# A change to a kernel

A Trainium2 kernel in raw Bass. Each change is traced through the code before it is run; then its result is given, and at the end why.

## The inputs

From the reference program:

~~~python
D_MODEL = 1024
BATCH = 1
SEQ = 256
DEPTH = 2
N_A_LAYERS = DEPTH // 2
N_B_LAYERS = DEPTH - N_A_LAYERS
D_FF = 2816
EPS = 1e-6
NEG = -1e30
M_HEADS = 8
M_DV = D_MODEL // M_HEADS
M_DQK = M_DV // 2
M_CHUNK = 64
N_QH = 16
N_KVH = 4
HEAD_DIM = 64
CMP_BLOCK = 32
CMP_STRIDE = 16
CMP_HIDDEN = 256
SEL_BLOCK = 64
SEL_TOPK = 16
WINDOW = 512
Q_BLOCK = 64
FORCE_SCORE = 1e4
N_MIXERS = 4
BLOCK_Q = 128
LN_EPS = 1e-5
RMS_EPS = 1e-6
DN_ALPHA = (2 * DEPTH) ** 0.25
DN_BETA = (8 * DEPTH) ** -0.25
ROPE_THETA = 500000.0
ROPE_FRACTION = 4
FOX_HEADS = 8
FOX_HEAD_DIM = D_MODEL // FOX_HEADS
DSA_HEADS = 8
DSA_HEAD_DIM = D_MODEL // DSA_HEADS
DSA_ROPE_DIM = DSA_HEAD_DIM // ROPE_FRACTION
DSA_NOPE_DIM = DSA_HEAD_DIM - DSA_ROPE_DIM
DSA_KV_RANK = 128
IDX_HEADS = 8
IDX_DIM = 64
IDX_ROPE_DIM = IDX_DIM // ROPE_FRACTION
TOPK_MAX = 256
RWKV_HEAD_DIM = 64
RWKV_HEADS = D_MODEL // RWKV_HEAD_DIM
RWKV_DECAY_LORA = 64
RWKV_AAA_LORA = 64
RWKV_GN_EPS = 64e-5
RET_HEADS = 4
def setup_inputs(seed=0):
    out = dict(first_inputs(seed))
    for name, value in second_inputs(seed + 1).items():
        if name != "x":
            out[name + "_2"] = value
    return out
def setup_inputs(seed=0):
    import zlib
    import numpy as np
    out = dict(_drawn_inputs(seed))
    spreads = {}
    factors = {'ffn_norm': 2.954,
     'a_g_head': 5.048,
     'kv_norm': 8.0,
     'cmp_pe': 8.0,
     'k_norm': 8.0,
     'b_q_norm': 8.0,
     'dsa_kv_norm_g_2': 8.0}
    for name, (base, spread) in spreads.items():
        noise = np.random.default_rng([zlib.crc32(name.encode()), seed]).standard_normal(out[name].shape)
        drawn = base * np.exp(spread * noise) if base else spread * noise
        out[name] = jnp.asarray(drawn.astype(out[name].dtype))
    for name, factor in factors.items():
        out[name] = (out[name] * factor).astype(out[name].dtype)
    return out
~~~

## The kernel

This version passes the check below. Parts that the changes do not touch are left out, as marked.

~~~python
from contextlib import ExitStack
import numpy as np
import concourse.bass as bass
from concourse import mybir
F32 = mybir.dt.float32
F32R = mybir.dt.float32r
U32 = mybir.dt.uint32
I32 = mybir.dt.int32
ALU = mybir.AluOpType
ACT = mybir.ActivationFunctionType
AX = mybir.AxisListType.X
P = 128
D = 1024
T = 256
KT = D // P
NT = T // P
# ... lines 17 to 19 left out
EPS = 1e-6
LN_EPS = 1e-5
ALPHA = (2 * 2) ** 0.25
BIG = 1e30
# ... lines 24 to 27 left out
QH, KVH, HD = 16, 4, 64
NCMP = 15
C_ID = 0
C_CAUS = 128
C_CMASK = C_CAUS + 256
C_CKEEP = C_CMASK + 64
# ... lines 34 to 71 left out
def program(nc, a, out):
    A_CHUNK, B_CHUNK = "A", "B"
    stages = {
        "mlstm": (a["a_w_in"][0], [(A_CHUNK, 2048, 272), (A_CHUNK, 2320, 384), (A_CHUNK, 2704, 384),
                                   (A_CHUNK, 1024, 512), (A_CHUNK, 1536, 512), (B_CHUNK, 0, 512), (B_CHUNK, 512, 512)]),
        "kv": (a["kv_w"], [(A_CHUNK, 0, 512), (A_CHUNK, 512, 512), (A_CHUNK, 1024, 512)]),
        "nsa": (a["b_w_in"][0], [(A_CHUNK, 0, 512), (A_CHUNK, 512, 512), (A_CHUNK, 1024, 48)]),
        "fox": (a["fox_w_in_2"], [(A_CHUNK, 2736, 344), (A_CHUNK, 2048, 344), (A_CHUNK, 2392, 344), (B_CHUNK, 3080, 512),
# ... lines 80 to 88 left out
    first_piece, first_chunk, pieces = {}, {}, []
    n_chunks = 0
    for name in order:
        first_piece[name] = len(pieces)
        first_chunk[name] = n_chunks
        if name.startswith("ffn"):
            pieces += [None] * (3 * NI + (4 if name == "ffn2" else 0))
        elif name in outs:
            pieces += out_pieces(outs[name])
        else:
# ... lines 99 to 105 stand in the diff
            return ctx.enter_context(nc.sbuf_tensor(name, shape, dt))
        def sem(name):
            return ctx.enter_context(nc.semaphore(name))
        PS = ctx.enter_context(nc.psum_tensor("PS", [P, 8, 512], F32))
# ... lines 110 to 114 left out
        XH = sb("XH", [P, KT, T], F32R)
        XL = sb("XL", [P, KT, T], F32R)
        xs_at = (nc.sbuf_base + 31) // 32 * 32
        xs = sb("xs", [P, NT, D])
        gh_at = (nc.sbuf_base + 31) // 32 * 32
        GH = sb("GH", [P, 2, T], F32R)
# ... lines 121 to 127 left out
        scr = sb("scr", [P, 1024])
        con = sb("con", [P, C_ALL])
        par = sb("par", [P, P])
        qgain = sb("qgain", [P, 1])
        w2s = sb("w2s", [P, 2, 2, HD])
        bif = sb("bif", [HEADS, 3])
        ss = sb("ss", [P, 32])
# ... lines 135 to 137 left out
        rr = sb("rr", [P, 32])
        lns = sb("lns", [P, 8])
        sn = sb("sn", [P, 2])
        rn = sb("rn", [P, 2])
        ri = sb("ri", [P, 2])
        r2 = sb("r2", [P, 2])
        nmin = sb("nmin", [P, 96])
        zsum = sb("zsum", [P, 96])
        rz = sb("rz", [P, 96])
        n_cm = sb("n_cm", [P, 3 * 32])
# ... lines 148 to 154 left out
        ident = con[:, C_ID:C_ID + P]
        caus = con[:, C_CAUS:C_CAUS + 256]
        zcol = con[:, C_CAUS:C_CAUS + 1]
        cmask = con[:, C_CMASK:C_CMASK + 64].rearrange("p (t n) -> p t n", t=NT)
        ckeep = con[:, C_CKEEP:C_CKEEP + 64].rearrange("p (t n) -> p t n", t=NT)
# ... lines 160 to 176 left out
        KTS, VTS, KB, VB, v_k, v_kd, v_cd, v_ct, v_sc, v_scT = carve(
            0, 2 * KVH * T, 2 * NT * T, KVH * 64, 2 * KVH * P, 1024, 2048, 2048, 2048, 256, 256)
        KTS = KTS.rearrange("p (b h t) -> p b h t", b=2, h=KVH)
        VTS = VTS.rearrange("p (b t d) -> p b t d", b=2, t=NT)
        KB = KB.rearrange("p (h n) -> p h n", h=KVH)
        VB = VB.rearrange("p (h k n) -> p h k n", h=KVH, k=2)
# ... lines 183 to 194 left out
        MIX = AW - 4096
        t_S, t_PT = carve(MIX, 2048, 2048)
        wide = t_S
# ... lines 198 to 206 left out
        t_S = t_S.rearrange("p (b j s) -> p b j s", b=2, j=4)
        t_PT = t_PT.rearrange("p (b s j t) -> p b s j t", b=2, s=2, j=4)
        n_qT, n_gt, n_cs, n_cpT = carve(keep, 2048, 96, 1024, 1024)
        n_qT = n_qT.rearrange("p (k t) -> p k t", k=KT)
        n_gt = n_gt.rearrange("p (t c) -> p t c", t=NT)
        n_cs = n_cs.rearrange("p (t h n) -> p t h n", t=NT, h=QH)
        n_cpT = n_cpT.rearrange("p (t g q) -> p t g q", t=NT, g=KVH)
# ... lines 214 to 240 left out
        lo_done = sem("lo_done")
        used = sem("used")
# ... lines 243 to 246 left out
        root_out = sem("root_out")
# ... lines 248 to 264 left out
        chunk_act = sem("chunk_act")
        chunk_dve = sem("chunk_dve")
# ... lines 267 to 270 left out
        by_act = sem("by_act")
# ... lines 272 to 278 left out
        s_ready = sem("s_ready")
        masked = sem("masked")
        expd = sem("expd")
        scaled = sem("scaled")
        pt_ps = sem("pt_ps")
        pt_act = sem("pt_act")
        pt_dve = sem("pt_dve")
        pv_done = sem("pv_done")
        z_raw = sem("z_raw")
        z_hi = sem("z_hi")
        z_ready = sem("z_ready")
        cs_ps = sem("cs_ps")
        cs_neg = sem("cs_neg")
# ... lines 292 to 297 stand in the diff
        ol_ready = sem("ol_ready")
# ... lines 299 to 305 stand in the diff
        gains = {"ffn0": R_FFN, "ffn1": R_FFN + 8, "ffn2": R_FFN + 16, "ffn3": R_FFN + 24, "mlstm": R_MIX,
                 "nsa": R_MIX + 8, "kv": R_KV, "mlstm_out": R_HEAD}
# ... lines 308 to 333 left out
        for_act_names = ["abs0", "block0", "block1", "abs1", "ln00", "ln01", "ln10", "ln11"]
        for_act_no = {name: k + 1 for k, name in enumerate(for_act_names)}
# ... lines 336 to 346 stand in the diff
        in_ffn2 = ("ct0", "ct1", "ct2", "ct3", "kt0", "kt1", "kt2", "kt3", "c0", "c0T", "kcmp", "kcmpT", "c1", "c1T", "vcmp")
# ... lines 348 to 351 left out
        def chunk_end(stage, c):
            return first_piece[stage] + sum(2 if n * KT > PIECE else 1 for _, _, n in stages[stage][1][:c + 1])
# ... lines 354 to 364 left out
            return 3 * i + 4 + inserted(f, i + 2) if i < NI - 1 else 3 * i + 2 + inserted(f, NI)
# ... lines 366 to 373 stand in the diff
            return c0 + skip - 2064, n - skip, skip
# ... lines 375 to 382 left out
        def place(j, w):
            return 512 * (j % 2) + w * (j // 2)
        index_parts = [(0, (0, 2, 4, 6)), (0, (1, 3, 5, 7)), (1, (0, 2)), (1, (4, 6)), (1, (1, 3)), (1, (5, 7))]
        def second_tiles(u):
            return sum(unit_t[:u + 1])
        O_ps = PS[:, 6:8, :].rearrange("p b (k t) -> p (b k) t", t=P)
# ... lines 389 to 485 left out
        def _(pe):
# ... lines 487 to 491 left out
            def product(o, terms, start, stop):
                for i, (xh, xl, wh, wl) in enumerate(terms):
                    mm(o, xl, wh, start=start and i == 0, stop=False, skip_group_check=True)
                    mm(o, xh, wl, start=False, stop=False, skip_group_check=True)
                for i, (xh, _, wh, _) in enumerate(reversed(terms)):
                    last = mm(o, xh, wh, start=False, stop=stop and i == len(terms) - 1, skip_group_check=True)
                return last
# ... lines 499 to 512 left out
            def first_products(o, name, t, banks, los=(0, 0)):
                for i, (w, ks) in enumerate(banks):
                    if los[i]:
                        pe.wait_ge(lo_done, los[i])
                    pe.wait_ge(turned_hi, 4 * turns.index(name) + 2 * t + w + 1)
                    for j, (k, wh, wl) in enumerate(ks):
                        xh = XH[:, k, t * P:t * P + P]
                        mm(o, xh, wl, start=i == 0 and j == 0, stop=False, skip_group_check=True)
                        mm(o, xh, wh, start=False, stop=False, skip_group_check=True)
            def last_products(o, name, t, w, ks, stop):
                for j, (k, wh, _) in enumerate(ks):
                    pe.wait_ge(x_ready, x_at(name, t, k))
                    last = mm(o, XL[:, k, t * P:t * P + P], wh, start=False, stop=stop and j == len(ks) - 1,
                              skip_group_check=True)
                return last
# ... lines 528 to 675 left out
            def parts_n(p, k, n):
                return (whi[:, p % SLOTS, 0:k * n].rearrange("p (k n) -> p k n", k=k),
                        wlo[:, p % SLOTS, 0:k * n].rearrange("p (k n) -> p k n", k=k))
# ... lines 679 to 705 left out
            def side(name):
# ... lines 707 to 709 left out
                    pe.wait_ge(side_act, looks(back, "act"))
# ... lines 711 to 756 stand in the diff
                    t, g = i // 2, i % 2
                    w = P * (t + 1)
                    if t:
                        pe.wait_ge(masked, 4 * (u0 + 2))
                        pe.wait_ge(chunk_dve, first_chunk[stage] + len(stages[stage][1]))
                    for j in range(4):
                        at = score_at(i, j)
                        last = scores(score_bank(i)[:, at:at + w], t, g, 0, j, w)
                    last.then_inc(s_ready, 1)
                def turn_p(i):
# ... lines 767 to 777 left out
                def value(i):
                    u, t, g = u0 + i, i // 2, i % 2
                    pe.wait_ge(pt_act, u + 1)
                    if t:
                        pe.wait_ge(pt_dve, second_tiles(u))
                    values(t, g, 0, t_PT[:, u % 2, :, :, :]).then_inc(pv_done, 1)
# ... lines 784 to 811 left out
                def values(t, g, b, PT):
                    for j in range(4):
                        for s in range(t + 1):
                            last = mm(O_ps[:, 4 * g + j, :], V(s, 4 * g + j), PT[:, s, j, :],
                                      start=s == 0, stop=s == t, skip_group_check=True)
                    return last
# ... lines 818 to 921 left out
            def compressing(i, t):
# ... lines 923 to 930 left out
                elif (i, t) == (6, 0):
                    o = side("kcmp")
                    for k in range(2):
                        last = mm(o[:, 0:HD], v_scT[:, k, :], w2s[:, 0, k, :], start=k == 0, stop=k == 1,
                                  skip_group_check=True)
                    last.then_inc(side_ps, 1)
                elif (i, t) == (7, 0):
                    o = side("kcmpT")
                    pe.wait_ge(side_src, src_no["kcmpT"])
                    tr(o[:, 0:P], v_kc, ident).then_inc(side_ps, 1)
# ... lines 941 to 944 left out
                elif (i, t) == (9, 0):
                    o = side("vcmp")
                    for g in range(KVH):
                        for k in range(2):
                            last = mm(o[:, g * HD:g * HD + HD], v_rep[:, k, g, :, :],
# ... lines 950 to 996 stand in the diff
            chunk("fox", 1)
            pe.wait_ge(chunk_act, first_chunk["fox"] + 1)
            pe.wait_ge(chunk_dve, first_chunk["fox"] + 1)
# ... lines 1000 to 1072 left out
            def index_products(i):
                t, heads = index_parts[i]
                o, w = side(f"idx{i}"), P * (t + 1)
                for j, hh in enumerate(heads):
                    half = slice(64 * (hh % 2), 64 * (hh % 2) + 64)
                    last = mm(o[:, j * w:j * w + w], d_qiT[half, hh // 2, t * P:t * P + P], d_kiT[half, 0:w],
                              start=True, stop=True, skip_group_check=True)
                last.then_inc(side_ps, 1)
# ... lines 1081 to 1087 stand in the diff
                for k in (2 * j, 2 * j + 1):
                    for t in range(NT):
                        last = tr(PS[:, q_bank[j], (k % 2) * T + t * P:(k % 2) * T + t * P + P],
                                  xs[:, t, k * P:k * P + P], ident)
                last.then_inc(q_ps, 1)
            for i in range(4, 6):
                index_products(i)
            pe.wait_ge(qT_act, 4)
            pe.wait_ge(qT_dve, 4)
# ... lines 1097 to 1117 left out
        def _(act):
# ... lines 1119 to 1121 left out
            def link(ins):
                steps[0] += 1
                ins.then_inc(act_step, 1)
                act.wait_ge(act_step, steps[0])
# ... lines 1126 to 1128 left out
            def split_to(p_end):
                for p in range(split[0], min(p_end, NP)):
                    hi(p, pieces[p][1] if pieces[p] else PIECE)
                split[0] = max(split[0], min(p_end, NP))
# ... lines 1133 to 1164 left out
                def exps(t, i):
                    if t == 0:
                        act.wait_ge(a_ready, n0 + i + 1)
                    else:
                        act.wait_ge(used, p0 + in_piece(f, i) + 2)
                    A(ffe[:, t, :], PS[:, 4 + t, 0:FC], ACT.Sigmoid, scale=rn[:, t:t + 1]).then_inc(exp_done, 1)
# ... lines 1171 to 1192 left out
            def even_bank(stage, c):
                split_to(min(chunk_end(stage, c) + AHEAD, first_piece["dsa_out"] + (4 if c == 5 else 1))
                         if stage == "dsa" else chunk_end(stage, c) + AHEAD)
                act.wait_ge(chunk_ps, first_chunk[stage] + c + 1)
                return bank_of(stage, c, 0)
            def side(name):
                act.wait_ge(side_ps, made(side_no[name]))
# ... lines 1200 to 1224 stand in the diff
                    c = 4 * u + j
                    act.wait_ge(masked, c + 1)
                    A(t_S[:, u % 2, j, 0:w], t_S[:, u % 2, j, 0:w], ACT.Exp, scale=-1.0, bias=nmin[:, c:c + 1],
                      accum_out=zsum[:, c:c + 1]).then_inc(expd, 1)
            def first_of_pt(stage, i):
                u = unit0[stage] + i
                act.wait_ge(pt_ps, u + 1)
                A(t_PT[:, u % 2, 0, :, :].rearrange("p j t -> p (j t)"), PS[:, 4 + i if i < 2 else 4, :], ACT.Copy)\
                    .then_inc(pt_act, 1)
            def z_parts(stage):
                def finish(t, _):
                    act.wait_ge(z_raw, 2 * (zstage[stage] - 1) + t + 1)
                    A(XH[:, :, t * P:t * P + P], z_mix, ACT.Copy).then_inc(z_hi, 1)
# ... lines 1238 to 1330 left out
            def compressing(i, t):
# ... lines 1332 to 1350 left out
                elif (i, t) == (8, 1):
                    o = side("c1T")
                    for k in range(2):
                        src = o[:, k * P:k * P + P].rearrange("p (g n) -> p g n", g=KVH)
                        last = A(v_rep[:, k, :, :, :], src.unsqueeze(2).to_broadcast([P, KVH, 4, 32]), ACT.Copy)
# ... lines 1356 to 1382 stand in the diff
            o = even_bank("fox", 0)
            A(f_f[:, 0, :], o[:, 336:344], ACT.Copy)
            A(f_v[:, 0, 688:1024], o[:, 0:336], ACT.Copy).then_inc(chunk_act, 1)
            o = even_bank("fox", 1)
            A(f_v[:, 0, 0:344], o[:, 0:344], ACT.Copy).then_inc(chunk_act, 1)
            def silu_sigmoid(stage, c, m):
                o = even_bank(stage, c)
                A(f_gate[:, m:m + 2, :], two(o), ACT.Sigmoid)
                act.wait_ge(used, chunk_end(stage, c))
# ... lines 1392 to 1488 left out
        def _(dve):
# ... lines 1490 to 1492 left out
            def link(ins):
                steps[0] += 1
                ins.then_inc(dve_step, 1)
                dve.wait_ge(dve_step, steps[0])
# ... lines 1497 to 1500 left out
            def split_to(p_end):
                for p in range(split[0], min(p_end, NP)):
                    lo(p, pieces[p][1] if pieces[p] else PIECE)
                split[0] = max(split[0], min(p_end, NP))
# ... lines 1505 to 1518 left out
            def mean_square(w, n, eps, of=ss):
                link(V.tensor_scalar(rv[:, 0:w], of[:, 0:w], 1.0 / n, eps, ALU.mult, ALU.add))
# ... lines 1521 to 1541 left out
            def two(x):
                return x.rearrange("p (m t) -> p m t", m=2)
# ... lines 1544 to 1607 left out
            def odd_bank(stage, c):
                split_to(chunk_end(stage, c) + AHEAD)
                dve.wait_ge(used, chunk_end(stage, c))
                return bank_of(stage, c, 1)
# ... lines 1612 to 1656 stand in the diff
                                           1.0, BIG * 4, ALU.add, ALU.min, nmin[:, 4 * u + j:4 * u + j + 1])\
                        .then_inc(masked, 1)
            def scale_four(stage, i):
                u, w = unit0[stage] + i, P * (i // 2 + 1)
                dve.wait_ge(expd, 4 * u + 4)
                link(V.reciprocal(rz[:, 4 * u:4 * u + 4], zsum[:, 4 * u:4 * u + 4]))
                for j in range(4):
                    V.tensor_scalar(t_S[:, u % 2, j, 0:w], t_S[:, u % 2, j, 0:w], rz[:, 4 * u + j:4 * u + j + 1],
                                    None, ALU.mult).then_inc(scaled, 1)
# ... lines 1666 to 1669 left out
            def low_of_z(stage, t, z):
                dve.wait_ge(z_hi, 2 * zstage[stage] + t + 1)
                V.tensor_tensor(XL[:, :, t * P:t * P + P], z, XH[:, :, t * P:t * P + P].bitcast(F32), ALU.subtract)\
                    .then_inc(z_ready, 1)
# ... lines 1674 to 1864 left out
            def compressing(i, t):
# ... lines 1866 to 1913 left out
                elif (i, t) == (9, 0):
                    o = side("vcmp")
                    for j in range(4):
                        q = slice(32 * j, 32 * j + 32)
                        last = V.tensor_copy(VB[q, :, j // 2, HD * (j % 2):HD * (j % 2) + HD],
# ... lines 1919 to 1971 stand in the diff
            o = odd_bank("fox", 0)
            V.tensor_copy(f_f[:, 1, :], o[:, 336:344])
            V.tensor_copy(f_v[:, 1, 688:1024], o[:, 0:336]).then_inc(chunk_dve, 1)
            o = odd_bank("fox", 1)
            V.tensor_copy(f_v[:, 1, 0:344], o[:, 0:344]).then_inc(chunk_dve, 1)
            def silu_gate(stage, c, m):
                if stage == "fox":
                    split_to(chunk_end(stage, c) + AHEAD)
                dve.wait_ge(chunk_act, first_chunk[stage] + c + 1)
# ... lines 1981 to 2091 left out
            V.tensor_copy(xs[:, 1, 512:1024], bank_of("dsa", 3, 1)).then_inc(chunk_dve, 1)
# ... lines 2093 to 2170 left out
def kernel(**inputs):
# ... lines 2172 to 2182 left out
    args["con"] = nc.dram_tensor("con_dram", arr.shape, F32, kind="ExternalInput").ap()
# ... lines 2184 to 2187 left out
~~~

## The check

Each version is built for the chip and then run in the instruction-level simulator with its race detector on. The run must end, and the outputs must be finite and agree with the reference within bounds. A version can fail by a data race, a semaphore race, a deadlock, NaN or inf, wrong values, a read of memory that it has not written, or a refusal by the build. The simulator fills memory that was never written with NaN and refuses most reads of bytes that still belong to an earlier tile.

## Change 1, to the kernel above

~~~diff
--- before.py
+++ after.py
@@ -99,7 +99,7 @@
             w, chunks = stages[name]
             for _, c0, n in chunks:
                 pieces += chunk_pieces(w, c0, n)
-            n_chunks += len(chunks)
+            n_chunks += 0 if name == "nsa" else len(chunks)
     NP = len(pieces)
     with ExitStack() as ctx:
         def sb(name, shape, dt=F32):
@@ -292,6 +292,17 @@
         cs_exp = sem("cs_exp")
         q_norm = sem("q_norm")
         q_ps = sem("q_ps")
+        n_ps = sem("n_ps")
+        n_in = sem("n_in")
+        n_const = sem("n_const")
+        n_score = sem("n_score")
+        n_least = sem("n_least")
+        n_exp = sem("n_exp")
+        n_scaled = sem("n_scaled")
+        n_turned = sem("n_turned")
+        n_pt_act = sem("n_pt_act")
+        n_pt_dve = sem("n_pt_dve")
+        n_sum = sem("n_sum")
         qT_act = sem("qT_act")
         qT_dve = sem("qT_dve")
         for_act = sem("for_act")
@@ -299,7 +310,7 @@
         uv_done = sem("uv_done")
         idx_acc = sem("idx_acc")
         out_sent = sem("out_sent")
-        roots = ["ffn0", "mlstm", "head", "ffn1", "kv", "keys", "kcmp", "nsa", "q", "ffn3", "ln00", "ln01", "ckv",
+        roots = ["ffn0", "mlstm", "head", "ffn1", "kv", "keys", "kcmp", "nsa", "q0", "q1", "ffn3", "ln00", "ln01", "ckv",
                  "ln10", "ln11"]
         norms = ["ffn0", "mlstm", "ffn1", "kv", "nsa", "ffn3"]
         turns = ["ffn0", "mlstm", "mlstm_out", "ffn1", "kv", "ffn2", "nsa", "ffn3", "fox", "dsa"]
@@ -336,11 +347,8 @@
         by_act_names = ["log0", "og", "fh0", "c0", "fh1", "c1", "gates", "log1", "ln00", "ln01", "ln10", "ln11"]
         by_act_no = {name: k + 1 for k, name in enumerate(by_act_names)}
         src_no = {name: k + 1 for k, name in enumerate(sources)}
-        unit0 = {"nsa": 0, "fox": 16, "dsa": 20}
-        units = {"nsa": [(t, g, b) for t in range(NT) for g in range(KVH) for b in range(2)],
-                 "fox": [(t, g, 0) for t in range(NT) for g in range(2)],
-                 "dsa": [(t, g, 0) for t in range(NT) for g in range(2)]}
-        unit_t = [t for st in ("nsa", "fox", "dsa") for t, _, _ in units[st]]
+        unit0 = {"fox": 0, "dsa": 4}
+        unit_t = [0, 0, 1, 1] * 2
         zstage = {"nsa": 0, "fox": 1, "dsa": 2}
         def looks(k, who):
             return sum(1 for _, w in sides[:k + 1] if w == who)
@@ -366,8 +374,25 @@
         def turn_bank(name, t, w):
             if name == "mlstm_out":
                 return 4 + 2 * t + w
-            return w if t and name != "dsa" else 6 + w
+            return w if t and name not in ("nsa", "dsa") else 6 + w
         q_bank = (0, 1, 4, 5)
+        n_units = [(0, g, None) for g in range(KVH)] + [(1, g, b) for g in range(KVH) for b in range(2)]
+        n_ident, n_later = GH[:, 0, 0:P], GH[:, 0, P:2 * P]
+        def n_bank(t, c):
+            return ((4, 5, 0), (1, 2, 3))[t][c]
+        def n_rows(k):
+            return (8, P) if k < KVH else (4, T)
+        def n_cols(k):
+            at = 8 * k if k < KVH else 4 * k + 4 * KVH
+            return slice(at, at + n_rows(k)[0])
+        def n_slot(k, b, j):
+            return 4 * (j % 2) + 2 * b + j // 2 if k < KVH else 2 * (j % 2) + j // 2
+        def n_score_banks(k):
+            n, w = n_rows(k)
+            return PS[:, 2 * (k % 2):2 * (k % 2) + 2, :].rearrange("p b n -> p (b n)").rearrange("p (j s) -> p j s", j=n)
+        def n_weights(k):
+            n, w = n_rows(k)
+            return wide[:, 1024 * (k % 2):1024 * (k % 2) + 1024].rearrange("p (j s) -> p j s", j=n)
         def og_part(c):
             _, c0, n = stages["mlstm"][1][c]
             skip = 16 if c0 == 2048 else 0
@@ -711,46 +736,6 @@
                 if back >= 0 and looks(back, "dve"):
                     pe.wait_ge(side_dve, looks(back, "dve"))
                 return side_bank(name)
-            def attend(stage, scores, values, finish=None):
-                todo, u0 = units[stage], unit0[stage]
-                def score(i):
-                    t, g, b = todo[i]
-                    u, w = u0 + i, P * (todo[i][0] + 1)
-                    if i >= 2:
-                        pe.wait_ge(masked, 4 * (u - 1))
-                    bank = PS[:, 2 * (u % 2):2 * (u % 2) + 2, :].rearrange("p b n -> p (b n)")
-                    for j in range(4):
-                        last = scores(bank[:, place(j, w):place(j, w) + w], t, g, b, j, w)
-                    last.then_inc(s_ready, 1)
-                def turn_p(i):
-                    u, t = u0 + i, todo[i][0]
-                    pe.wait_ge(scaled, 4 * (u + 1))
-                    if u:
-                        pe.wait_ge(pt_act, u)
-                    if second_tiles(u - 1) and u:
-                        pe.wait_ge(pt_dve, second_tiles(u - 1))
-                    for s in range(t + 1):
-                        for j in range(4):
-                            last = tr(PS[:, 4 + s, j * P:j * P + P], t_S[:, u % 2, j, s * P:s * P + P], ident)
-                    last.then_inc(pt_ps, 1)
-                def value(i):
-                    u, (t, g, b) = u0 + i, todo[i]
-                    pe.wait_ge(pt_act, u + 1)
-                    if t:
-                        pe.wait_ge(pt_dve, second_tiles(u))
-                    if i and todo[i - 1][0] != t:
-                        if finish:
-                            finish(0)
-                        pe.wait_ge(z_ready, 2 * zstage[stage] + 1)
-                    values(t, g, b, t_PT[:, u % 2, :, :, :]).then_inc(pv_done, 1)
-                score(0)
-                for i in range(len(todo)):
-                    if i + 1 < len(todo):
-                        score(i + 1)
-                    if i:
-                        value(i - 1)
-                    turn_p(i)
-                value(len(todo) - 1)
             def attend_four(stage, scores, values, fill, uv=None):
                 u0, name = unit0[stage], f"{stage}_out"
                 def score(i):
@@ -950,47 +935,142 @@
                                       w2s[:, 1, k, :], start=k == 0, stop=k == 1, skip_group_check=True)
                     last.then_inc(side_ps, 1)
             ffn(2, compressing)
-            for c in range(3):
-                chunk("nsa", c)
-            pe.wait_ge(q_norm, 1)
-            for j in range(4):
-                for k in (2 * j, 2 * j + 1):
-                    for t in range(NT):
-                        last = tr(PS[:, 4 + j, (k % 2) * T + t * P:(k % 2) * T + t * P + P],
-                                  xs[:, t, k * P:k * P + P], ident)
+            def n_chunk(t, c):
+                n, end = stages["nsa"][1][c][2], chunk_end("nsa", c)
+                o = PS[:, n_bank(t, c), 0:n]
+                if t == 0:
+                    pe.wait_ge(lo_done, end)
+                if c == 0:
+                    banks = []
+                    for w in range(2):
+                        wh, wl = parts_n(end - 2 + w, 4, n)
+                        banks.append((w, [(4 * w + k, wh[:, k, :], wl[:, k, :]) for k in range(4)]))
+                    first_products(o, "nsa", t, banks)
+                    for w, ks in banks:
+                        last = last_products(o, "nsa", t, w, ks, w == 1)
+                        if t == 1:
+                            last.then_inc(used, 1)
+                else:
+                    ps = [(end - 2, 4), (end - 1, 4)] if c == 1 else [(end - 1, 8)]
+                    for i, (p, kn) in enumerate(ps):
+                        wh, wl = parts_n(p, kn, n)
+                        last = product(o, [(XH[:, kn * i + k, t * P:t * P + P], XL[:, kn * i + k, t * P:t * P + P],
+                                            wh[:, k, :], wl[:, k, :]) for k in range(kn)],
+                                       start=i == 0, stop=i == len(ps) - 1)
+                        if t == 1:
+                            last.then_inc(used, 1)
+                if t == 0:
+                    last.then_inc(n_ps, 1)
+            def q_turned(t, half, bank):
+                for k in range(4):
+                    kk = 4 * half + k
+                    last = tr(PS[:, bank, k * P:k * P + P], xs[:, t, kk * P:kk * P + P], ident)
                 last.then_inc(q_ps, 1)
-            pe.wait_ge(qT_act, 2)
-            pe.wait_ge(qT_dve, 2)
-            for t in range(NT):
+            def cmp_scores(t, bank):
                 for k in range(KT):
-                    last = mm(PS[:, t, 64 * k:64 * k + 64], n_qT[:, k, t * P:t * P + P], KB[:, k // 2, :],
+                    last = mm(PS[:, bank, 64 * k:64 * k + 64], n_qT[:, k, t * P:t * P + P], KB[:, k // 2, :],
                               start=True, stop=True, skip_group_check=True)
                 last.then_inc(cs_ps, 1)
-            def turn_cmp():
-                pe.wait_ge(cs_neg, 2)
-                for t in range(NT):
-                    for g in range(KVH):
-                        last = tr(PS[:, 4 + t, g * P:g * P + P], n_cs[:, t, 4 * g:4 * g + 4, :], ident)
-                    last.then_inc(cs_ps, 1)
-                pe.wait_ge(cs_exp, 2)
-                pe.wait_ge(cs_neg, 3)
-            turn_cmp()
-            def n_scores(o, t, g, b, j, w):
-                half = slice(64 * (j % 2), 64 * (j % 2) + 64)
-                return mm(o, n_qT[half, 2 * g + j // 2, t * P:t * P + P], KTS[half, b, g, 0:w], start=True, stop=True,
-                          skip_group_check=True)
-            def n_values(t, g, b, PT):
-                if b == 0:
+            def cmp_turned(t, bank):
+                pe.wait_ge(cs_neg, 2 * t + 2)
+                for g in range(KVH):
+                    last = tr(PS[:, bank, g * P:g * P + P], n_cs[:, t, 4 * g:4 * g + 4, :], ident)
+                last.then_inc(cs_ps, 1)
+            def cmp_values(t):
+                pe.wait_ge(cs_exp, t + 3)
+                for g in range(KVH):
                     for jj in range(2):
-                        mm(O_ps[:, 2 * g + jj, :], VB[:, g, jj, :], n_cpT[:, t, g, :], start=jj == 0, stop=False,
+                        last = mm(O_ps[:, 2 * g + jj, :], VB[:, g, jj, :], n_cpT[:, t, g, :], start=False,
+                                  stop=True, skip_group_check=True)
+                last.then_inc(n_sum, 1)
+            def n_scores(k):
+                t, g, one = n_units[k]
+                if k == 0:
+                    pe.wait_ge(n_const, 1)
+                    pe.wait_ge(n_in, 4)
+                elif k == 1:
+                    pe.wait_ge(n_in, 6)
+                else:
+                    pe.wait_ge(n_exp, k - 1)
+                if k == KVH:
+                    pe.wait_ge(qT_act, 2)
+                    pe.wait_ge(qT_dve, 2)
+                o, (n, w) = n_score_banks(k), n_rows(k)
+                for m in range(2):
+                    mm(o[:, n // 2 * m:n // 2 * m + n // 2, P * t:P * t + P], n_ident,
+                       n_later.unsqueeze(1).to_broadcast([P, n // 2, P]), start=True, stop=False, skip_group_check=True)
+                for b in range(2) if one is None else (one,):
+                    for j in range(4):
+                        half = slice(64 * (j % 2), 64 * (j % 2) + 64)
+                        last = mm(o[:, n_slot(k, b, j), :], n_qT[half, 2 * g + j // 2, t * P:t * P + P],
+                                  KTS[half, b, g, 0:w], start=False, stop=True, skip_group_check=True)
+                last.then_inc(n_score, 1)
+            def n_turn(k):
+                t, _, one = n_units[k]
+                pe.wait_ge(n_scaled, k + 1)
+                if k:
+                    pe.wait_ge(n_pt_act, k)
+                    pe.wait_ge(n_pt_dve, k)
+                for x in range(2):
+                    for j in range(4):
+                        p_ = n_weights(k)[:, n_slot(k, x, j), :] if one is None else                             n_weights(k)[:, n_slot(k, one, j), x * P:x * P + P]
+                        last = tr(PS[:, 4 + x, j * P:j * P + P], p_, ident)
+                last.then_inc(n_turned, 1)
+            def n_values(k):
+                t, g, one = n_units[k]
+                pe.wait_ge(n_pt_act, k + 1)
+                pe.wait_ge(n_pt_dve, k + 1)
+                if k == KVH:
+                    pe.wait_ge(z_ready, 1)
+                for x in range(2):
+                    b, s = (x, 0) if one is None else (one, x)
+                    for par_ in range(2):
+                        mm(O_ps[64 * par_:64 * par_ + 64, 2 * g:2 * g + 2, :], VTS[:, b, s, HD * g:HD * g + HD],
+                           t_PT[:, k % 2, x, par_:4:2, :], start=g % 2 == 0 and b == 0 and x == 0, stop=False,
                            skip_group_check=True)
-                for s in range(t + 1):
-                    for par_ in range(2):
-                        last = mm(O_ps[64 * par_:64 * par_ + 64, 2 * g:2 * g + 2, :],
-                                  VTS[:, b, s, HD * g:HD * g + HD], PT[:, s, par_:4:2, :], start=False,
-                                  stop=b == 1 and s == t, skip_group_check=True)
-                return last
-            attend("nsa", n_scores, n_values)
+            n_chunk(0, 0)
+            for w in range(2):
+                turn_h("nsa", 1, w)
+            n_chunk(0, 1)
+            n_chunk(0, 2)
+            n_chunk(1, 0)
+            pe.wait_ge(q_norm, 1)
+            for half in range(2):
+                q_turned(0, half, 6 + half)
+            n_chunk(1, 1)
+            pe.wait_ge(qT_act, 1)
+            pe.wait_ge(qT_dve, 1)
+            cmp_scores(0, 4)
+            n_chunk(1, 2)
+            n_scores(0)
+            n_scores(1)
+            pe.wait_ge(q_norm, 2)
+            for half in range(2):
+                q_turned(1, half, 6 + half)
+            for k in range(len(n_units)):
+                if k + 2 < len(n_units):
+                    n_scores(k + 2)
+                if k == 0:
+                    pe.wait_ge(cs_neg, 1)
+                n_turn(k)
+                if k == 3:
+                    pe.wait_ge(cs_exp, 3)
+                if k:
+                    n_values(k - 1)
+                if k == 0:
+                    pe.wait_ge(qT_act, 2)
+                    pe.wait_ge(qT_dve, 2)
+                    cmp_scores(1, 7)
+                elif k == 2:
+                    pe.wait_ge(cs_neg, 3)
+                    cmp_turned(0, 7)
+                elif k == KVH:
+                    cmp_values(0)
+                elif k == len(n_units) - 2:
+                    pe.wait_ge(n_exp, k + 1)
+                    cmp_turned(1, 2 * (k % 2))
+            n_values(len(n_units) - 1)
+            cmp_values(1)
             out_stage("nsa_out")
             ffn(3)
             chunk("fox", 0)
@@ -1081,7 +1161,7 @@
             for i in range(4):
                 index_products(i)
             chunk("dsa", 4)
-            pe.wait_ge(q_norm, 2)
+            pe.wait_ge(q_norm, 3)
             pe.wait_ge(chunk_act, first_chunk["dsa"] + 4)
             pe.wait_ge(chunk_dve, first_chunk["dsa"] + 4)
             for j in range(4):
@@ -1200,25 +1280,6 @@
                 return side_bank(name)
             def two(x):
                 return x.rearrange("p (m t) -> p m t", m=2)
-            def attend(stage, finish):
-                todo, u0 = units[stage], unit0[stage]
-                def exps(i):
-                    u, w = u0 + i, P * (todo[i][0] + 1)
-                    for j in range(4):
-                        c = 4 * u + j
-                        act.wait_ge(masked, c + 1)
-                        A(t_S[:, u % 2, j, 0:w], t_S[:, u % 2, j, 0:w], ACT.Exp, scale=-1.0, bias=nmin[:, c:c + 1],
-                          accum_out=zsum[:, c:c + 1]).then_inc(expd, 1)
-                exps(0)
-                for i in range(len(todo)):
-                    if i + 1 < len(todo):
-                        exps(i + 1)
-                    act.wait_ge(pt_ps, u0 + i + 1)
-                    A(t_PT[:, (u0 + i) % 2, 0, :, :].rearrange("p j t -> p (j t)"), PS[:, 4, :], ACT.Copy)\
-                        .then_inc(pt_act, 1)
-                    if i and todo[i - 1][0] != todo[i][0]:
-                        finish(0, u0 + i)
-                finish(1, u0 + len(todo))
             def exps_four(stage, i):
                 u, w = unit0[stage] + i, P * (i // 2 + 1)
                 for j in range(4):
@@ -1356,27 +1417,83 @@
                     last.then_inc(side_act, 1)
             ffn(2, compressing)
             turn("nsa")
+            A(n_ident, ident, ACT.Copy)
+            A(n_later, caus[:, P:2 * P], ACT.Copy).then_inc(n_const, 1)
             root_of("nsa")
-            for c in (0, 1):
-                o = even_bank("nsa", c)
-                A(xs[:, 0, 512 * c:512 * c + 512], o, ACT.Identity, scale=rn[:, 0:1]).then_inc(chunk_act, 1)
-            o = even_bank("nsa", 2)
-            A(n_gt[:, 0, :], o[:, 0:48], ACT.Identity, scale=rn[:, 0:1]).then_inc(chunk_act, 1)
-            act.wait_ge(chunk_act, first_chunk["nsa"] + 3)
-            act.wait_ge(chunk_dve, first_chunk["nsa"] + 3)
+            first = first_piece["nsa"]
+            def n_landed(t, c):
+                if t == 0:
+                    act.wait_ge(n_ps, c + 1)
+                else:
+                    act.wait_ge(used, chunk_end("nsa", c))
+                return PS[:, n_bank(t, c), :]
+            def q_in(t, c):
+                o, cols = n_landed(t, c), slice(512 * c, 512 * c + 512)
+                A(xs[:, t, cols], o, ACT.Identity, scale=rn[:, t:t + 1])
+                if t:
+                    act.wait_ge(root_out, roots.index("q0") + 1)
+                A(scr[:, cols], o, ACT.Square, scale=rn[:, t:t + 1]).then_inc(n_in, 1)
+            def gates_in(t):
+                o = n_landed(t, 2)
+                A(n_gt[:, t, :], o[:, 0:48], ACT.Identity, scale=rn[:, t:t + 1]).then_inc(n_in, 1)
+            def q_gained(t, bank):
+                A(n_qT[:, 0:4, t * P:t * P + P], PS[:, bank, :].rearrange("p (k t) -> p k t", k=4), ACT.Identity,
+                  scale=qgain[:, 0:1]).then_inc(qT_act, 1)
+            def cmp_exp(t):
+                act.wait_ge(cs_neg, 2 * t + 1)
+                A(n_cs[:, t, :, :], n_cs[:, t, :, :], ACT.Exp, scale=-1.0).then_inc(cs_exp, 1)
+            def cmp_out(t, bank):
+                act.wait_ge(cs_ps, t + 3)
+                A(n_cpT[:, t, :, :].rearrange("p g q -> p (g q)"), PS[:, bank, :], ACT.Copy).then_inc(cs_exp, 1)
+            def n_exps(k):
+                if k >= 2:
+                    act.wait_ge(n_turned, k - 1)
+                act.wait_ge(n_least, k + 1)
+                o, c = n_score_banks(k), n_cols(k).start
+                for j in range(n_rows(k)[0]):
+                    last = A(n_weights(k)[:, j, :], o[:, j, :], ACT.Exp, scale=-1.0, bias=nmin[:, c + j:c + j + 1],
+                             accum_out=zsum[:, c + j:c + j + 1])
+                last.then_inc(n_exp, 1)
+            def n_first_of_pt(k):
+                act.wait_ge(n_turned, k + 1)
+                A(t_PT[:, k % 2, 0, :, :].rearrange("p j t -> p (j t)"), PS[:, 4, :], ACT.Copy).then_inc(n_pt_act, 1)
+            def n_z(t):
+                act.wait_ge(n_sum, t + 1)
+                A(XH[:, :, t * P:t * P + P], O_ps, ACT.Copy).then_inc(z_hi, 1)
+            q_in(0, 0)
+            q_in(0, 1)
+            split_to(first + 5)
+            gates_in(0)
+            split_to(first + 7)
+            q_in(1, 0)
+            act.wait_ge(q_ps, 1)
+            q_gained(0, 6)
+            q_in(1, 1)
+            gates_in(1)
+            act.wait_ge(n_in, 6)
             A(n_gt, n_gt, ACT.Sigmoid).then_inc(by_act, 1)
-            for j in (0, 2):
-                act.wait_ge(q_ps, j + 1)
-                A(n_qT[:, 2 * j:2 * j + 2, :], two(PS[:, 4 + j, :]), ACT.Identity, scale=qgain[:, 0:1])\
-                    .then_inc(qT_act, 1)
-            act.wait_ge(cs_neg, 1)
-            A(n_cs, n_cs, ACT.Exp, scale=-1.0).then_inc(cs_exp, 1)
-            act.wait_ge(cs_ps, 3)
-            A(n_cpT[:, 0, :, :].rearrange("p g q -> p (g q)"), PS[:, 4, :], ACT.Copy).then_inc(cs_exp, 1)
-            def n_finish(t, u):
-                act.wait_ge(pv_done, u)
-                A(XH[:, :, t * P:t * P + P], O_ps, ACT.Copy).then_inc(z_hi, 1)
-            attend("nsa", n_finish)
+            n_exps(0)
+            act.wait_ge(q_ps, 3)
+            q_gained(1, 6)
+            n_exps(1)
+            cmp_exp(0)
+            for k in range(len(n_units)):
+                n_first_of_pt(k)
+                if k == KVH:
+                    n_z(0)
+                if k + 2 < len(n_units):
+                    n_exps(k + 2)
+                if k == 1:
+                    cmp_exp(1)
+                elif k == 2:
+                    cmp_out(0, 7)
+                elif k == KVH + 2:
+                    split_to(first + 8)
+                elif k == KVH + 4:
+                    split_to(first + 9)
+                elif k == len(n_units) - 2:
+                    cmp_out(1, 2 * (k % 2))
+            n_z(1)
             turn("ffn3", "nsa_out")
             ffn(3)
             turn("fox")
@@ -1612,45 +1729,11 @@
             def side(name):
                 dve.wait_ge(side_ps, made(side_no[name]))
                 return side_bank(name)
-            def attend(stage, masks, finish, gate=None):
-                todo, u0 = units[stage], unit0[stage]
-                def mask(i):
-                    (t, g, b), u = todo[i], u0 + i
-                    w = P * (t + 1)
-                    dve.wait_ge(s_ready, u + 1)
-                    if u >= 2:
-                        dve.wait_ge(pt_ps, u - 1)
-                    bank = PS[:, 2 * (u % 2):2 * (u % 2) + 2, :].rearrange("p b n -> p (b n)")
-                    for j in range(4):
-                        V.tensor_tensor_reduce(t_S[:, u % 2, j, 0:w], bank[:, place(j, w):place(j, w) + w], masks(t, g, j), 1.0, BIG * 4,
-                                               ALU.add, ALU.min, nmin[:, 4 * u + j:4 * u + j + 1]).then_inc(masked, 1)
-                def scale(i):
-                    (t, g, b), u = todo[i], u0 + i
-                    w = P * (t + 1)
-                    r = rz[:, 4 * u:4 * u + 4]
-                    dve.wait_ge(expd, 4 * u + 4)
-                    link(V.reciprocal(r, zsum[:, 4 * u:4 * u + 4]))
-                    if gate:
-                        link(V.tensor_tensor(r, r, gate(t, g, b), ALU.mult))
-                    for j in range(4):
-                        V.tensor_scalar(t_S[:, u % 2, j, 0:w], t_S[:, u % 2, j, 0:w], rz[:, 4 * u + j:4 * u + j + 1],
-                                        None, ALU.mult).then_inc(scaled, 1)
-                mask(0)
-                for i in range(len(todo)):
-                    if i + 1 < len(todo):
-                        mask(i + 1)
-                    scale(i)
-                    if todo[i][0]:
-                        dve.wait_ge(pt_ps, u0 + i + 1)
-                        V.tensor_copy(t_PT[:, (u0 + i) % 2, 1, :, :].rearrange("p j t -> p (j t)"), PS[:, 5, :])\
-                            .then_inc(pt_dve, 1)
-                    if i and todo[i - 1][0] != todo[i][0]:
-                        finish(0, u0 + i)
-                finish(1, u0 + len(todo))
             def mask_four(stage, i, mask):
                 u, w = unit0[stage] + i, P * (i // 2 + 1)
                 dve.wait_ge(s_ready, u + 1)
-                dve.wait_ge(pt_ps, u - 1)
+                if u >= 2:
+                    dve.wait_ge(pt_ps, u - 1)
                 for j in range(4):
                     at = score_at(i, j)
                     V.tensor_tensor_reduce(t_S[:, u % 2, j, 0:w], score_bank(i)[:, at:at + w], mask(i // 2, i % 2, j),
@@ -1919,53 +2002,84 @@
                                              o[q, 0:256].rearrange("p (h d) -> p h d", h=KVH))
                     last.then_inc(side_dve, 1)
             ffn(2, compressing)
-            for c in (0, 1):
-                o = odd_bank("nsa", c)
-                V.tensor_scalar(xs[:, 1, 512 * c:512 * c + 512], o, rn[:, 1:2], None, ALU.mult).then_inc(chunk_dve, 1)
-            dve.wait_ge(chunk_act, first_chunk["nsa"] + 2)
-            dve.wait_ge(chunk_dve, first_chunk["nsa"] + 2)
-            xs32 = xs[:, :, :].rearrange("p t (h d) -> p (t h) d", d=HD)
-            sq32 = wide.rearrange("p (h d) -> p h d", d=HD)
-            link(V.tensor_tensor(sq32, xs32, xs32, ALU.mult))
-            link(V.tensor_reduce(ss[:, 0:32], sq32, AX, ALU.add))
-            o = odd_bank("nsa", 2)
-            V.tensor_scalar(n_gt[:, 1, :], o[:, 0:48], rn[:, 1:2], None, ALU.mult).then_inc(chunk_dve, 1)
-            mean_square(32, HD, EPS)
-            root("q", 32)
-            V.tensor_tensor(xs32, xs32, rr[:, 0:32].unsqueeze(2).to_broadcast([P, 32, HD]), ALU.mult)\
-                .then_inc(q_norm, 1)
-            dve.wait_ge(by_act, by_act_no["gates"])
-            for j in (1, 3):
-                dve.wait_ge(q_ps, j + 1)
-                V.tensor_scalar(n_qT[:, 2 * j:2 * j + 2, :], two(PS[:, 4 + j, :]), qgain[:, 0:1], None, ALU.mult)\
-                    .then_inc(qT_dve, 1)
-            cm_min, cm_sum = n_cm[:, 0:32], n_cm[:, 32:64]
-            cs32 = n_cs.rearrange("p t h n -> p (t h) n")
-            dve.wait_ge(cs_ps, 2)
-            for t in range(NT):
-                last = V.tensor_tensor(n_cs[:, t, :, :], PS[:, t, :].rearrange("p (h n) -> p h n", h=QH),
-                                       cmask[:, t:t + 1, :].to_broadcast([P, QH, 32]), ALU.add)
-            link(last)
-            link(V.tensor_reduce(cm_min, cs32, AX, ALU.min))
-            V.tensor_tensor(cs32, cs32, cm_min.unsqueeze(2).to_broadcast([P, 32, 32]), ALU.subtract)\
-                .then_inc(cs_neg, 1)
-            dve.wait_ge(cs_exp, 1)
-            for t in range(NT):
-                last = V.tensor_tensor(n_cs[:, t, :, :], n_cs[:, t, :, :],
-                                       ckeep[:, t:t + 1, :].to_broadcast([P, QH, 32]), ALU.mult)
-            link(last)
-            link(V.tensor_reduce(cm_sum, cs32, AX, ALU.add))
-            link(V.tensor_scalar(cm_sum, cm_sum, 1e-30, None, ALU.max))
-            link(V.reciprocal(cm_sum, cm_sum))
-            link(V.tensor_tensor(cm_sum.rearrange("p (t h) -> p t h", t=NT), cm_sum.rearrange("p (t h) -> p t h", t=NT),
-                                 n_gt[:, :, 0:QH], ALU.mult))
-            V.tensor_tensor(cs32, cs32, cm_sum.unsqueeze(2).to_broadcast([P, 32, 32]), ALU.mult).then_inc(cs_neg, 1)
-            dve.wait_ge(cs_ps, 4)
-            V.tensor_copy(n_cpT[:, 1, :, :].rearrange("p g q -> p (g q)"), PS[:, 5, :]).then_inc(cs_neg, 1)
-            def n_finish(t, u):
-                low_of_z("nsa", t, O_ps)
-            attend("nsa", lambda t, g, j: caus[:, P * (1 - t):2 * P], n_finish,
-                   lambda t, g, b: n_gt[:, t, QH * (b + 1) + 4 * g:QH * (b + 1) + 4 * g + 4])
+            first = first_piece["nsa"]
+            cm_min, cm_sum = n_cm[:, 0:QH], n_cm[:, 32:32 + QH]
+            def q_root(t):
+                dve.wait_ge(n_in, 3 * t + 2)
+                link(V.tensor_reduce(ss[:, 0:QH], scr[:, :].rearrange("p (h d) -> p h d", d=HD), AX, ALU.add))
+                mean_square(QH, HD, EPS)
+                root(f"q{t}", QH)
+            def q_normed(t):
+                q = xs[:, t, :].rearrange("p (h d) -> p h d", d=HD)
+                V.tensor_tensor(q, q, rr[:, 0:QH].unsqueeze(2).to_broadcast([P, QH, HD]), ALU.mult).then_inc(q_norm, 1)
+            def q_gained(t, bank):
+                dve.wait_ge(q_ps, 2 * t + 2)
+                V.tensor_scalar(n_qT[:, 4:8, t * P:t * P + P], PS[:, bank, :].rearrange("p (k t) -> p k t", k=4),
+                                qgain[:, 0:1], None, ALU.mult).then_inc(qT_dve, 1)
+            def cmp_least(t, bank):
+                dve.wait_ge(cs_ps, t + 1)
+                s = n_cs[:, t, :, :]
+                link(V.tensor_tensor(s, PS[:, bank, :].rearrange("p (h n) -> p h n", h=QH),
+                                     cmask[:, t:t + 1, :].to_broadcast([P, QH, 32]), ALU.add))
+                link(V.tensor_reduce(cm_min, s, AX, ALU.min))
+                V.tensor_tensor(s, s, cm_min.unsqueeze(2).to_broadcast([P, QH, 32]), ALU.subtract).then_inc(cs_neg, 1)
+            def cmp_shares(t):
+                dve.wait_ge(cs_exp, t + 1)
+                s = n_cs[:, t, :, :]
+                link(V.tensor_reduce(cm_sum, s, AX, ALU.add))
+                link(V.reciprocal(cm_sum, cm_sum))
+                dve.wait_ge(by_act, by_act_no["gates"])
+                link(V.scalar_tensor_tensor(out=cm_sum, in0=cm_sum, scalar=ckeep[:, t, 0:1], in1=n_gt[:, t, 0:QH],
+                                            op0=ALU.mult, op1=ALU.mult))
+                V.tensor_tensor(s, s, cm_sum.unsqueeze(2).to_broadcast([P, QH, 32]), ALU.mult).then_inc(cs_neg, 1)
+            def n_least_of(k):
+                dve.wait_ge(n_score, k + 1)
+                V.tensor_reduce(nmin[:, n_cols(k)], n_score_banks(k), AX, ALU.min).then_inc(n_least, 1)
+            def n_scale(k):
+                t, g, one = n_units[k]
+                r, (n, w) = rz[:, n_cols(k)], n_rows(k)
+                gates = n_gt[:, t, QH:3 * QH].rearrange("p (b g i j) -> p j b g i", b=2, g=KVH, i=2)
+                dve.wait_ge(n_exp, k + 1)
+                link(V.reciprocal(r, zsum[:, n_cols(k)]))
+                if one is None:
+                    link(V.tensor_tensor(r.rearrange("p (j b i) -> p j b i", j=2, b=2),
+                                         r.rearrange("p (j b i) -> p j b i", j=2, b=2), gates[:, :, :, g, :], ALU.mult))
+                else:
+                    link(V.tensor_tensor(r.rearrange("p (j i) -> p j i", j=2), r.rearrange("p (j i) -> p j i", j=2),
+                                         gates[:, :, one, g, :], ALU.mult))
+                V.tensor_tensor(n_weights(k), n_weights(k), r.unsqueeze(2).to_broadcast([P, n, w]), ALU.mult)                    .then_inc(n_scaled, 1)
+            def n_second_of_pt(k):
+                dve.wait_ge(n_turned, k + 1)
+                V.tensor_copy(t_PT[:, k % 2, 1, :, :].rearrange("p j t -> p (j t)"), PS[:, 5, :]).then_inc(n_pt_dve, 1)
+            split_to(first + 5)
+            q_root(0)
+            q_normed(0)
+            q_gained(0, 7)
+            split_to(first + 7)
+            q_root(1)
+            q_normed(1)
+            n_least_of(0)
+            n_least_of(1)
+            q_gained(1, 7)
+            cmp_least(0, 4)
+            for k in range(len(n_units)):
+                n_scale(k)
+                if k + 2 < len(n_units):
+                    n_least_of(k + 2)
+                if k == KVH + 1:
+                    low_of_z("nsa", 0, O_ps)
+                n_second_of_pt(k)
+                if k == 0:
+                    cmp_shares(0)
+                elif k == 1:
+                    cmp_least(1, 7)
+                elif k == 3:
+                    cmp_shares(1)
+                elif k == KVH + 2:
+                    split_to(first + 8)
+                elif k == KVH + 4:
+                    split_to(first + 9)
+            low_of_z("nsa", 1, O_ps)
             split_to(piece_end("nsa_out") + AHEAD - 1)
             update_and_turn("nsa_out", 1.0)
             ffn(3)
~~~

### Trace

1. Hunks in order.
- `n_chunks` skips nsa.
- Eleven `n_*` semaphores are added.
- Root `q` becomes `q0`, `q1`.
- `unit0` becomes fox 0, dsa 4, and `units` goes.
- `turn_bank` gives nsa banks 6/7 for both t.
- New helpers define banks, slots and columns, and GH holds `n_ident`, `n_later`.
- PE, ACT and DVE lose `attend`, and their nsa bodies are rewritten over banks 0-7, `scr`, `xs`, `wide`, `t_PT`, `nmin/zsum/rz`, `n_cs`, `n_cpT`.
- The dsa wait becomes `q_norm` 3.
- `mask_four` guards its `pt_ps` wait with `u >= 2`.

2. Counters shared with later stages. `q_ps`: four `q_turned` calls, as four before. `qT_act` and `qT_dve`: two each, so dsa's wait for 4 stands. `q_norm`: two, so dsa waits 3. `s_ready`, `masked`, `pt_ps`, `pv_done` and the like lose their nsa increments, and `unit0` falls by 16 to match. 16 and 20 become 0 and 4, so u%2 is unchanged. `second_tiles` sums the new `unit_t`. The chunk counters lose three each, matching `n_chunks`. How `bank_of` and `chunk` use the index is left out.

3. Projections. `n_chunk(0,0)` finishes writing bank 4 after `turned_hi` and `x_ready` for all k of t=0. That means both readers of banks 6/7 have finished, so is `turn_h("nsa",1,w)` into 6/7 safe? Yes, those same waits close it. Later `n_chunk(1,0)` waits on the t=1 counterparts before `q_turned(0,·,6+half)` reuses the banks. `used` rises only at t=1: 2, 2 and 1 pieces, reaching `chunk_end` 2, 4, 5, which `n_landed(1,c)` waits for.

4. Piece slots. All five nsa pieces stay resident until t=1, and ACT issues `split_to(first + 5)` only after `q_in(0,1)`, which needs `lo_done` first+4. Could this cycle? It depends on `SLOTS`, and on how far `ffn(2)` splits ahead; both are left out. With at least five slots and four pieces split ahead, ACT reaches +5, PE runs `n_chunk(0,2)` and then t=1, and +7 needs only the `used` counts of `n_chunk(1,0)`. No printed line shows a cycle.

5. `n_in` order is q(0,0), q(0,1), gates(0), q(1,0), q(1,1), gates(1) = 1..6. `n_scores(0)` writes banks 0 and 1, holding chunk (0,2) at count 3 and (1,0) at count 4; it waits 4. `n_scores(1)` takes banks 2, 3 and waits 6. `cmp_scores(0,4)` waits `qT_act` 1, and that ACT instruction is after both reads of bank 4.

6. `scr`. `q_in(1,c)` waits for root `q0` before its Square, and DVE asks for `q0` only after the linked reduction of `scr`. `q_root(1)` waits `n_in` 5. DVE uses `rr` in `q_normed(0)` before requesting `q1`. The code computing the roots is left out, including whether it keys on a name.

7. Masked scores. Does the ident matmul clear the right bits? The Trainium skill's PSUM page says `first_mm` clears the whole bank on the quadrants written, and later matmuls overwrite where bits are clear. For k=0, n=8, w=128: m=0 fills slots 0-3 (bank 0) and m=1 slots 4-7 (bank 1). Score matmuls with `start=False` add. For k=4, n=4, w=256: only columns 128..255 of each slot get the mask; columns 0..127 have clear bits and are overwritten by the scores. That matches the old `caus[:, P*(1-t):2P]`, provided its first half is zero as causality requires. Heads j%2 read different row halves, and `n_slot` puts these in different banks, so row tiles do not meet in one bank. Both mask operands are F32R, written by ACT and waited through `n_const`.

8. Softmax loop. `n_scores(k)` waits `n_exp` k-1, so unit k-2 has been read by ACT, and by DVE before it through `n_least`. `n_exps(k)` waits `n_turned` k-1 before reusing `wide` half k%2. `n_turn(k)` waits `n_pt_act` and `n_pt_dve` k for banks 4/5; at k=0 `cs_neg` 1 clears bank 4 and `n_in` clears 5. t_PT half k%2 is rewritten after `n_turned` k+1, later on PE than `n_values(k-2)`. Columns run 0..31, then 32..35 through 60..63, within 96.

9. Gates: slot order for k<4 is (j%2, b, j//2), and the rearrangement `p j b g i` at fixed g gives j, b, i. For k≥4 it is (j, i). The sigmoid lies before `n_exps(0)` on ACT, so `n_scale(0)` after `n_exp` 1 sees it.

10. O_ps. For g=0, x=0 each `par_` starts on its own two quadrants of bank 6; g=1 then overwrites clear columns without starting. g=2 starts bank 7. `cmp_values` adds after all groups, without start. Bank 7 in between: `cmp_scores(1,7)` after `qT_dve` 2; `cmp_turned(0,7)` at k=2 after `cs_neg` 3; `n_values(2)` at k=3 after `cs_exp` 3, ACT's evacuation. Bank 6 is first written by `n_values(0)` after `qT_act` 2. At t=1, `n_values(4)` waits `z_ready` 1.

11. Could k=4 and 5 deadlock? PE iteration 4: turn 4, values 3, `cmp_values(0)`, `n_sum` 1. ACT: first_of_pt 4, `n_z(0)`. PE iteration 5: scores 7 after `n_exp` 6, turn 5, then the `z_ready` wait. DVE at k=5: scale 5, `n_least_of(7)` on `n_score` 8, already issued by PE, then `low_of_z`. It moves. The end: `cmp_turned(1,0)` at k=10 waits `n_exp` 11; unit 11 holds banks 2/3, so bank 0 is free.

12. Compressed branch. Counts: `cs_neg` 1..4 = least0, shares0, least1, shares1; `cs_exp` = exp0, exp1, out0, out1; the waits agree. Dropping the full `ckeep` product is a value question. A masked column sits about 1e30 above the minimum, so it exponentiates to 0. A fully masked row gives ones with sum 32, finite, and `ckeep[:, t, 0:1]` zeroes it, since block 0 is the first visible. The clamp is unnecessary because the minimum contributes exp(0)=1. The table itself is left out.

13. `mask_four` at u=0,1 without `pt_ps`: it writes t_S after `s_ready`, which PE signals after all nsa transposes. That wait closes it.

14. Weighing. No printed fault was found. The riskiest access is the bank 7 and O_ps reuse, closed by `pe.wait_ge(cs_exp, 3)` and `pe.wait_ge(z_ready, 1)`. Remaining doubt is the unseen slot count, root code and chunk banks. The forecast is a pass.

Verdict before the run: it passes the check (chance of passing: 77 in 100).

### Result

The version passed the check. It also gave the right result on a Trainium2 chip.

## Why change 1 passed

A near version deadlocked:

~~~text
DeadlockException: Deadlock detected!
simulate(): machine quiescent with 19 timeline(s) still parked — deadlock:
  core 0 I-10808: parked on SemWait { wait: SyncWait { sync_type: semaphore, id: 166, ant_name: Some("cs_ps"), wait_mode: sem_ge_imm, wait_value: Some(3), wait_reg: None }, receive_overhead_ns: 7 }
  core 0 I-472: parked on SemWait { wait: SyncWait { sync_type: semaphore, id: 118, ant_name: Some("used"), wait_mode: sem_ge_imm, wait_value: Some(133), wait_reg: None }, receive_overhead_ns: 0 }
[cut]
~~~

From that version to this one:

~~~diff
--- before.py
+++ after.py
@@ -978,5 +978,5 @@
                 last.then_inc(cs_ps, 1)
             def cmp_values(t):
-                pe.wait_ge(cs_exp, 2 * t + 2)
+                pe.wait_ge(cs_exp, t + 3)
                 for g in range(KVH):
                     for jj in range(2):
@@ -1054,4 +1054,6 @@
                     pe.wait_ge(cs_neg, 1)
                 n_turn(k)
+                if k == 3:
+                    pe.wait_ge(cs_exp, 3)
                 if k:
                     n_values(k - 1)
@@ -1063,5 +1065,4 @@
                     pe.wait_ge(cs_neg, 3)
                     cmp_turned(0, 7)
-                    pe.wait_ge(cs_exp, 2)
                 elif k == KVH:
                     cmp_values(0)
@@ -1443,5 +1444,5 @@
                 A(n_cs[:, t, :, :], n_cs[:, t, :, :], ACT.Exp, scale=-1.0).then_inc(cs_exp, 1)
             def cmp_out(t, bank):
-                act.wait_ge(cs_ps, 2 * t + 2)
+                act.wait_ge(cs_ps, t + 3)
                 A(n_cpT[:, t, :, :].rearrange("p g q -> p (g q)"), PS[:, bank, :], ACT.Copy).then_inc(cs_exp, 1)
             def n_exps(k):
@@ -2017,5 +2018,5 @@
                                 qgain[:, 0:1], None, ALU.mult).then_inc(qT_dve, 1)
             def cmp_least(t, bank):
-                dve.wait_ge(cs_ps, 2 * t + 1)
+                dve.wait_ge(cs_ps, t + 1)
                 s = n_cs[:, t, :, :]
                 link(V.tensor_tensor(s, PS[:, bank, :].rearrange("p (h n) -> p h n", h=QH),
@@ -2024,5 +2025,5 @@
                 V.tensor_tensor(s, s, cm_min.unsqueeze(2).to_broadcast([P, QH, 32]), ALU.subtract).then_inc(cs_neg, 1)
             def cmp_shares(t):
-                dve.wait_ge(cs_exp, 2 * t + 1)
+                dve.wait_ge(cs_exp, t + 1)
                 s = n_cs[:, t, :, :]
                 link(V.tensor_reduce(cm_sum, s, AX, ALU.add))
~~~

The easiest place to break is the order of `cs_ps`. PE increments it in `cmp_scores(0, 4)`, `cmp_scores(1, 7)` at k=0, `cmp_turned(0, 7)` at k=2 and `cmp_turned(1, ...)` at k=10, so counts 1 to 4 go scores, scores, turned, turned. `cmp_least(t)` therefore needs t+1, and `dve.wait_ge(cs_ps, t + 1)` gives 1 and 2.

The near version had `dve.wait_ge(cs_ps, 2 * t + 1)`, which is 3 for t=1. The message shows a wait on `cs_ps` for 3, and of the near version's printed waits only this one has that value. DVE issues `cmp_least(1, 7)` at k=1. The third increment follows `n_turn(2)`, which needs `n_scaled` 3, and `pe.wait_ge(cs_neg, 3)`; DVE supplies both only after that wait. Neither engine can move. The park on `used` 133 is likely a consequence; the message does not name a pair.

The same interleaving makes `act.wait_ge(cs_ps, t + 3)` right: `cmp_out(0, 7)` needs 3, whereas the old `2 * t + 2` gave 2, met before the transposes land. What that alone would have done is not run.

The deciding rule, that a wait's value must match the order of increments, comes from the code. The passing version also ran correctly on a chip.

The trace in hindsight. Steps 10 to 12 decided it: bank 7 reuse behind `cs_exp` 3, the `z_ready` crossing, and the counts of `cs_neg` and `cs_exp`. None of them counted `cs_ps` (scores 1, 2; turned 3, 4), the semaphore on which the near version hung, so that risk was closed only in part.

Step 4 rested on unseen `SLOTS` and split depth, step 6 on unseen root code, steps 7 and 12 on unseen mask tables, and step 2 on unseen chunk banks. The pass and the chip's right result settle these doubts for this version.

To carry over. When several engines share one counting semaphore across interleaved iterations, list the producer's increments in program order and match each wait value to that list, then check that the awaited increment does not itself depend on the waiting engine's later work.
